# A change to a kernel

A Trainium2 kernel in raw Bass for eight cores. Each change is traced through the code before it is run; then its result is given, and at the end why.

## The inputs

From the reference program:

~~~python
D_MODEL = 1024
BATCH = 1
SEQ = 512
DEPTH = 1
N_MEM = 256
EPS = 1e-6
D_RNN = D_MODEL
LRU_BLOCKS = 8
LRU_BLOCK = D_RNN // LRU_BLOCKS
LRU_C = 8.0
CONV_W = 4
FOX_HEADS = 8
FOX_HEAD_DIM = D_MODEL // FOX_HEADS
D_FOX = FOX_HEADS * FOX_HEAD_DIM
Q_BLOCK = 128
MEM_HEADS = 4
MEM_HEAD_DIM = D_MODEL // MEM_HEADS
D_MEMATT = MEM_HEADS * MEM_HEAD_DIM
N_BRANCH = 3
D_FF = 4 * D_MODEL
OFF_LRU = 0
OFF_Q = OFF_LRU + D_RNN
OFF_K = OFF_Q + D_FOX
OFF_V = OFF_K + D_FOX
OFF_MQ = OFF_V + D_FOX
OFF_GATE = OFF_MQ + D_MEMATT
OFF_F = OFF_GATE + N_BRANCH * D_MODEL
N_IN = OFF_F + FOX_HEADS
kernel_name = 'hybrid_rglru_fox_memory_block'
_drawn_inputs = setup_inputs
def setup_inputs(seed: int = 0) -> dict:
    key = jax.random.key(seed)
    ks = jax.random.split(key, 26)
    f32 = jnp.float32
    def nrm(k, shape, fan_in):
        return jax.random.normal(k, shape, f32) * (fan_in ** -0.5)
    def gain(k):
        return 1.0 + 0.02 * jax.random.normal(k, (DEPTH, D_MODEL), f32)
    def small(k, shape):
        return 0.01 * jax.random.normal(k, shape, f32)
    a_c = jax.random.uniform(ks[8], (DEPTH, D_RNN), f32, minval=0.9, maxval=0.999)
    a0 = a_c ** (1.0 / LRU_C)
    lru_lambda = jnp.log(a0) - jnp.log1p(-a0)
    return {
        'x': jax.random.normal(ks[0], (BATCH, SEQ, D_MODEL), f32),
        'mem': jax.random.normal(ks[1], (BATCH, N_MEM, D_MODEL), f32),
        'g_mix_pre': gain(ks[2]),
        'w_in': nrm(ks[3], (DEPTH, D_MODEL, N_IN), D_MODEL),
        'conv_w': nrm(ks[4], (DEPTH, CONV_W, D_RNN), CONV_W),
        'conv_b': small(ks[5], (DEPTH, D_RNN)),
        'w_r': nrm(ks[6], (DEPTH, LRU_BLOCKS, LRU_BLOCK, LRU_BLOCK), LRU_BLOCK),
        'b_r': small(ks[7], (DEPTH, LRU_BLOCKS, LRU_BLOCK)),
        'w_i': nrm(ks[9], (DEPTH, LRU_BLOCKS, LRU_BLOCK, LRU_BLOCK), LRU_BLOCK),
        'b_i': small(ks[10], (DEPTH, LRU_BLOCKS, LRU_BLOCK)),
        'lru_lambda': lru_lambda,
        'b_f': jax.random.uniform(ks[11], (DEPTH, FOX_HEADS), f32, minval=1.0, maxval=6.0),
        'g_mem': gain(ks[12]),
        'w_mem_kv': nrm(ks[13], (DEPTH, D_MODEL, 2 * D_MEMATT), D_MODEL),
        'b_gate': small(ks[14], (DEPTH, N_BRANCH, D_MODEL)),
        'w_pa': nrm(ks[15], (DEPTH, D_RNN, D_MODEL), D_RNN),
        'w_pb': nrm(ks[16], (DEPTH, D_FOX, D_MODEL), D_FOX),
        'w_pc': nrm(ks[17], (DEPTH, D_MEMATT, D_MODEL), D_MEMATT),
        'w_o': nrm(ks[18], (DEPTH, D_MODEL, D_MODEL), D_MODEL),
        'g_mix_post': gain(ks[19]),
        'g_mlp_pre': gain(ks[20]),
        'w_up': nrm(ks[21], (DEPTH, D_MODEL, D_FF), D_MODEL),
        'w_down': nrm(ks[22], (DEPTH, D_FF, D_MODEL), D_FF),
        'g_mlp_post': gain(ks[23]),
    }
def setup_inputs(seed=0):
    import zlib
    import numpy as np
    out = dict(_drawn_inputs(seed))
    spreads = {}
    factors = {'g_mix_pre': 3.254,
     'b_r': 64.0,
     'b_i': 64.0,
     'g_mem': 8.0,
     'b_gate': 24.585,
     'g_mix_post': 10.343,
     'g_mlp_pre': 43.203,
     'g_mlp_post': 61.891,
     'conv_b': 8.0}
    for name, (base, spread) in spreads.items():
        noise = np.random.default_rng([zlib.crc32(name.encode()), seed]).standard_normal(out[name].shape)
        drawn = base * np.exp(spread * noise) if base else spread * noise
        out[name] = __import__('jax').numpy.asarray(drawn.astype(out[name].dtype))
    for name, factor in factors.items():
        out[name] = (out[name] * factor).astype(out[name].dtype)
    return out
~~~

## The kernel

This version passes the check below. Parts that the changes do not touch are left out, as marked.

~~~python
from contextlib import ExitStack
import numpy as np
import concourse.bass as bass
import concourse.mybir as mybir
F32 = mybir.dt.float32
F32R = mybir.dt.float32r
ALU = mybir.AluOpType
ACT = mybir.ActivationFunctionType
AX = mybir.AxisListType
NCORES = 8
P = 128
T = 512
OWN = T // NCORES
NT = T // P
D = 1024
KD = D // P
HALF = D // 2
NM = 256
MT = NM // P
HEADS = 8
MEM_HEADS = 4
CONV_W = 4
# ... lines 23 to 26 left out
OFF_F = 8 * D
FOX_SCALE = float(D // HEADS) ** -0.5
MEM_SCALE = float(D // MEM_HEADS) ** -0.5
MASKED = -1e30
LOG1P_TERMS = (1 / 15, 1 / 13, 1 / 11, 1 / 9, 1 / 7, 1 / 5, 1 / 3)
def four(name):
    return [(name, i) for i in range(4)]
UPS, DOWNS = ("up0", "up1", "up2", "up3"), ("dn0", "dn1", "dn2", "dn3")
BESIDE = four("q")[2:] + four("mq") + four("gc") + four("ga")
BESIDE_LRU = [BESIDE[b:b + 1] if b < 2 else BESIDE[2 * b - 2:2 * b] for b in range(KD)]
# ... lines 37 to 50 stand in the diff
    buffer, since = {}, {}
    for n in numbers:
        buffer[n] = min(free_at, key=lambda b: (free_at[b], b))
        since[n] = free_at[buffer[n]]
        free_at[buffer[n]] = n
    return buffer, since
BUFFER, SINCE = assign(STREAMED, {b: LATE_BUFFERS.get(b, FREE_AT_FIRST) for b in range(18)})
# ... lines 58 to 60 left out
LOAD_ORDER = sorted((n for n in range(len(SLOTS)) if n not in LRU_SLOTS[LRU_RAWS:]), key=lambda n: (SINCE[n], n))
RAW_BUFS = 1 + max(BUFFER.values())
USES = {n: sum(BUFFER[m] == BUFFER[n] for m in BUFFER if m < n) + 1 for n in BUFFER}
GEMMS = ("q", "mq", "gc", "ga", "gb", "pa", "pc", "pb", "wo")
BANK = {g: n % 2 for n, g in enumerate(GEMMS)}
GATES, BRANCHES = ("gc", "ga", "gb"), ("pa", "pc", "pb")
NATS = ("q", "mq", "yc")
NAT_BANK = (2, 3, 7)
WMK_BANK = (4, 5, 6, 7)
WMV_BANK = 4
WK_BANK = (2, 3, 1)
S_BANK = (4, 5, 6, 7)
# ... lines 73 to 75 left out
HID_BANK = (4, 5, 4, 5)
DN_BANK = 1
SUM_BANK, SQUARE_BANK = 6, 7
FILL_BANK = 1
# ... lines 80 to 88 stand in the diff
    STEPS += [("forget", 0)] if _b == 0 else [("lru_gates", _b - 1)]
    STEPS += BESIDE_LRU[_b][:1]
    STEPS += [("soft", 0)] if _b == 0 else []
    STEPS += [("roots", n) for n, batch in enumerate(SCAN_BATCHES) if batch[-1] == _b - 1]
    STEPS += BESIDE_LRU[_b][1:]
# ... lines 94 to 107 stand in the diff
STEPS += four("pb")[1:] + [("branch", "pb")] + four("wo")
STEPS += [("post", 0), ("row_sum", 0), ("row_sum", 1), ("turn_u2", 0)] + four("up0")
for _c, _next in enumerate(("up1", "up2", "dn0", "dn1")):
    if _c == 3:
        STEPS += four("up3")
    STEPS += [("relu", _c)] + four(_next)[:1] + [("hidden", _c)] + four(_next)[1:]
STEPS += four("dn2") + four("dn3") + [("norm_out", 0), ("row_sum", 2)]
GAIN_BANK = 6
TURN_BANK = (4, 2, 6, 4, 2, 2)
# ... lines 117 to 122 stand in the diff
    def __call__(self, ins):
        self.n += 1
        ins.then_inc(self.sem, 1)
        self.eng.wait_ge(self.sem, self.n)
def build_program():
    nc = bass.Bass("TRN2", target_bir_lowering=False)
    dram = lambda name, shape: nc.dram_tensor(name, shape, F32, kind="ExternalInput").ap()
    x_win = dram("x_win", [NT, P, D])
    x_own_in = dram("x_own", [P, HALF])
    mem_rows = dram("mem", [MT, P, D])
# ... lines 133 to 145 stand in the diff
    with ctx:
        KB = 1024
        base = -(-nc.sbuf_base // 32) * 32
        ctx.enter_context(nc.sbuf_tensor("arena", [P, 206 * 256], F32))
        def at(name, kib, shape, dt=F32):
            return nc.alloc_sbuf_tensor_at(name, [P] + shape, dt, offset=base + int(kib * KB))
        def sem(name):
            return ctx.enter_context(nc.semaphore(name))
        RAW, LRU_W, LRU_HI, UT, U, F, PR, XC, XCT, RR, GATE, OWNST, YA, YC, YB, QT, MQT, NAT, MERGED, CONST = (
            0, 64, 72, 80, 112, 128, 160, 168, 170, 174, 176, 182, 184, 186, 188, 190, 192, 194, 198, 200)
        SLOT_AT = [RAW + 8 * b for b in range(8)] + [LRU_W, LRU_HI, U, U + 8, PR, F, F + 8, UT + 24, F + 16, F + 24]
        raw = [at(f"raw{b}", kib, [2 * D]) for b, kib in enumerate(SLOT_AT)]
        LRU_AT = (LRU_W, LRU_W + 4, YC)
        lru_raw = [at(f"lru_raw{b}", kib, [D]) for b, kib in enumerate(LRU_AT)]
        lru_lo = [at(f"lru_lo{b}", kib, [D], F32R) for b, kib in enumerate(LRU_AT)]
        lru_hi = [at(f"lru_hi{b}", LRU_HI + 4 * b, [D], F32R) for b in range(2)]
        uT = at("uT", UT, [2, KD, T], F32R)
        u = at("u", U, [NT, D])
# ... lines 164 to 178 stand in the diff
        mqT = at("mqT", MQT, [KD, OWN])
        qT = at("qT", QT, [KD, OWN])
        wri_raw = at("wri_raw", PR, [KD, 2, P])
        xc = [at(f"xc{n}", kib, [T]) for n, kib in enumerate((XC, XCT + 2))]
        lru_r = at("lru_r", RR, [T])
        RING_AT = [F + 6 * s for s in range(LRU_RING)]
        lru_t = [at(f"lru_t{s}", kib, [T]) for s, kib in enumerate(RING_AT)]
        lru_x = [at(f"lru_x{s}", kib + 2, [T]) for s, kib in enumerate(RING_AT)]
        lru_a = [at(f"lru_a{s}", kib + 4, [T]) for s, kib in enumerate(RING_AT)]
        tri = at("tri", PR, [T])
        head_of = at("head_of", XCT + 2, [T])
        head_of_r = at("head_of_r", XCT + 2, [T], F32R)
        valid_row = at("valid_row", RR, [T])
        c_hi = at("c_hi", XCT, [T], F32R)
        c_lo = at("c_lo", RR, [T], F32R)
        f_row = at("f_row", XCT, [T])
        fox_q = at("fox_q", F, [2, KD, T], F32R)
        fox_p = at("fox_p", PR, [4, T])
        fox_pT = at("fox_pT", F, [2, NT, T], F32R)
        fox_mixed = at("fox_mixed", F + 16, [KD, T])
        gate = at("gate", GATE, [3, HALF])
        ya = at("ya", YA, [KD, OWN])
        yb = at("yb", YB, [KD, OWN])
        yc = at("yc", YC, [KD, OWN])
        prod = nat[1]
        merged = at("merged", MERGED, [HALF])
        x_own = at("x_own_sb", XC, [HALF])
        g_post = at("g_post", OWNST, [HALF])
        g_pre2 = at("g_pre2", MQT, [HALF])
        g_post2 = at("g_post2", YA, [HALF])
        h1 = at("h1", UT, [HALF])
        u2 = at("u2", UT + 2, [HALF])
        branch = at("branch", UT + 4, [HALF])
        u2T = at("u2T", UT + 6, [KD, OWN])
        mg = at("mg", UT + 8, [KD, OWN])
        hidden = at("hidden", UT + 12, [4, KD, OWN])
        relu = nat
# ... lines 216 to 229 stand in the diff
        eps = stat[:, 0, 15:16]
        rows = at("rows", CONST + 4.625, [4, 8])
        ps = ctx.enter_context(nc.psum_tensor("ps", [P, 8, HALF], F32))
        landed = [sem(f"landed{b}") for b in range(RAW_BUFS)]
# ... lines 234 to 237 left out
        g_mix_landed, g_mix_spread, g_mix_ready, g_mem_landed, params_landed, bias_landed = (
            sem("g_mix_landed"), sem("g_mix_spread"), sem("g_mix_ready"), sem("g_mem_landed"), sem("params_landed"), sem("bias_landed"))
        consts_ready, eps_ready = sem("consts_ready"), sem("eps_ready")
# ... lines 241 to 243 left out
        nat_ready, nat_turned, nat_used = sem("nat_ready"), sem("nat_turned"), sem("nat_used")
# ... lines 245 to 247 left out
        mem_q_hi, mem_q_lo = sem("mem_q_hi"), sem("mem_q_lo")
# ... lines 249 to 255 left out
        scan_t, scan_a, scan_xa, scan_root, scan_in, scanned, ya_ready = (
            sem("scan_t"), sem("scan_a"), sem("scan_xa"), sem("scan_root"), sem("scan_in"), sem("scanned"), sem("ya_ready"))
# ... lines 258 to 281 left out
        def heads_view(bank):
            return ps[:, bank].rearrange("p (k n) -> p k n", n=OWN)
# ... lines 284 to 292 left out
        def _(sp):
            def load(n):
# ... lines 295 to 311 left out
                elif b in (16, 17) and USES[n] == 1:
                    sp.wait_ge(*used("wv", 3))
# ... lines 314 to 328 left out
            sp.dma_start(y_out, branch[:]).then_inc(stored, 16)
            sp.wait_ge(stored, 16)
        @block.gpsimd
# ... lines 332 to 338 stand in the diff
                            pattern=[[-1, P]], channel_multiplier=1).then_inc(consts_ready, 1)
            q = slice(0, OWN)
            link(G.memset(pair[:], 0.0))
            for h in range(2):
                half = pair[:, h * OWN:(h + 1) * OWN]
                for b in (0, -OWN):
                    link(G.affine_select(out=half, in_=half, compare_op=ALU.not_equal, fill=1.0, base=b,
                                         pattern=[[-1, OWN]], channel_multiplier=1))
            link(G.memset(causal[q], 0.0))
            G.affine_select(out=causal[q], in_=causal[q], compare_op=ALU.is_ge, fill=MASKED, base=0,
                            pattern=[[-1, OWN]], channel_multiplier=1).then_inc(consts_ready, 1)
            def spread(dst, row, landed_sem):
                for h in range(2):
                    half = row[:, h * HALF:(h + 1) * HALF]
                    pool.dma_start(dst[h * OWN:(h + 1) * OWN], half.partition_broadcast(OWN)[:, 0]).then_inc(landed_sem, 16)
            for name, i in STEPS:
                if (name, i) == ("lru", 0):
                    pool.wait_ge(xc_begun, 1)
                    pool.dma_start(g_mem_all[:], gains["g_mem"].partition_broadcast(P)[:, 0]).then_inc(g_mem_landed, 16)
                    for g in GATES:
                        b = "abc".index(g[1])
                        spread(gate[:, GATES.index(g)], b_gate_in[b:b + 1], bias_landed)
                elif name == "roots":
                    for b in SCAN_BATCHES[i]:
# ... lines 363 to 365 left out
                        G.tensor_tensor(lru_x[s][:], lru_x[s][:], lru_t[s][:], ALU.mult).then_inc(scan_in, 1)
                elif name == "mem_scores":
# ... lines 368 to 370 left out
                    pool.dma_start(valid_row[0:HEADS], valid_row_in).then_inc(valid_landed, 16)
# ... lines 372 to 377 left out
                    G.affine_select(out=head_of[0:HEADS], in_=head_of[0:HEADS], compare_op=ALU.is_ge, fill=0.0,
                                    base=OWN - 1, pattern=[[-1, T]], channel_multiplier=OWN).then_inc(fox_consts, 1)
                elif name == "u_hl" and i == NT - 1:
                    pool.wait_ge(fs_done, 4)
                    link(G.tensor_copy(u_hl[:, 0, i], u[:, i]))
                    G.tensor_tensor(u_hl[:, 1, i], u[:, i], u_hl[:, 0, i].bitcast(F32), ALU.subtract).then_inc(u_hl_lo_pool, 1)
                elif (name, i) == ("gate", "gb"):
                    pool.wait_ge(*used("gb", 3))
# ... lines 386 to 389 left out
        def _(act):
            A = nc.scalar.activation
            link = Link(act, act_link)
            def split(b):
# ... lines 394 to 396 left out
                A(lru_hi[b % 2][:], lru_raw[b % LRU_RAWS][:], ACT.Copy).then_inc(lru_w_hi, 1)
            def norm(n):
                src = u[:, X_TILE[n]] if n < NT else mem_in[:, n - NT]
# ... lines 400 to 402 left out
                if n == NT:
                    act.wait_ge(nat_turned, 1)
                A(squares[:] if n < NT else ps[:, 2:4].rearrange("p b n -> p (b n)"), src, ACT.Square, accum_out=stat[:, 0, n:n + 1]).then_inc(norm_sum, 1)
# ... lines 406 to 408 left out
                A(stat[:, 2, n:n + 1], stat[:, 0, n:n + 1], ACT.Sqrt, scale=1.0 / D, bias=eps).then_inc(norm_std, 1)
            def high(n):
                bank = TURN_BANK[n]
                src = ps[:, bank:bank + 2].rearrange("p b (k n) -> p (b k) n", n=P)
# ... lines 413 to 417 left out
                dst = uT[:, 0, :, X_TILE[n] * P:(X_TILE[n] + 1) * P] if n < NT else memT[:, 0, :, (n - NT) * P:(n - NT + 1) * P]
                A(dst, src, ACT.Copy).then_inc(turned_hi, 1)
            def row_norm(n, src, ready, value):
                act.wait_ge(ready, value)
# ... lines 422 to 432 stand in the diff
                    norm(i)
                elif name == "gain":
                    act.wait_ge(g_mix_spread, 1)
                    A(g_mix_all[:], ps[:, GAIN_BANK:GAIN_BANK + 2].rearrange("p b n -> p (b n)"), ACT.Copy).then_inc(g_mix_ready, 1)
                elif name == "split":
                    split(i)
                elif name == "high_low":
                    high(i)
                elif name == "nat" and i != "yc":
                    n = NATS.index(i)
                    act.wait_ge(*used(i, 3))
                    A(nat[n % 2][:], ps[:, BANK[i]], ACT.Copy, scale=(FOX_SCALE, MEM_SCALE)[n]).then_inc(nat_ready, 1)
                elif name == "nat_turn":
                    n = NATS.index(i)
                    act.wait_ge(nat_turned, n + 1)
                    A(chunks((qT, mqT, yc)[n][:]), turned_view(NAT_BANK[n]), ACT.Copy).then_inc(nat_used, 1)
                elif name == "gate":
                    b = GATES.index(i)
                    act.wait_ge(gate_in, b + 1)
                    A(gate[:, b], gate[:, b], ACT.Tanh, scale=0.5).then_inc(gate_ready, 1)
                elif name == "branch" and i == "pb":
                    for h in range(2):
                        act.wait_ge(mg_turned, h + 1)
                        A(chunks(mg[:])[:, 2 * h:2 * h + 2], turned_half(MG_BANK[h]), ACT.Copy, scale=0.5).then_inc(mg_ready, 1)
                elif name == "post":
                    nc.scalar.preload_act_table(ACT.Sqrt)
                    row_norm(0, ps[:, BANK["wo"]], *used("wo", 3))
                    row_norm(1, h1[:], h1_ready, 1)
# ... lines 461 to 467 stand in the diff
                    A(f_row[0:2 * HEADS], ps[0:2 * HEADS, 6], ACT.Copy).then_inc(f_copied, 1)
                elif name == "soft":
                    nc.scalar.preload_act_table(ACT.Exp)
                    act.wait_ge(soft_in, 1)
                    link(A(soft[:, 1], soft[:, 0], ACT.Abs))
                    A(soft[:, 2], soft[:, 1], ACT.Exp, scale=-1.0).then_inc(soft_exp, 1)
                elif name == "lru":
# ... lines 475 to 478 left out
                        act.wait_ge(ri_done, i - 1)
                        act.wait_ge(lru_ix, i - 1)
                    A(xc[i % 2][:], ps[:, 4 + i % 2], ACT.Identity, scale=cols[:, CW + CONV_W - 1, i:i + 1],
# ... lines 482 to 490 stand in the diff
                        A(mem_p[:, b], ps[:, 2, b * NM:(b + 1) * NM], ACT.Exp, bias=rows[:, 1, b:b + 1],
                          accum_out=rows[:, 2, b:b + 1]).then_inc(ms_exp, 1)
                elif name == "mem_hl":
                    act.wait_ge(ms_done, 1)
                    A(mem_hl[:, 0, i], mem_in[:, i], ACT.Copy).then_inc(mem_hl_hi, 1)
                elif name == "mem_turn":
                    act.wait_ge(mt_done, 1)
                    A(mem_pT[:, 0], ps[:, 3].rearrange("p (j n) -> p j n", n=NM), ACT.Copy).then_inc(mt_hi, 1)
                elif name == "mem_mix":
                    act.wait_ge(mm_done, i + 1)
                    A(mem_mixed[:, 2 * i:2 * i + 2], mixed_view(i), ACT.Copy).then_inc(mm_ready, 1)
                elif name == "lru_gates":
# ... lines 503 to 508 left out
                    if i >= LRU_RING:
                        act.wait_ge(ya_ready, i - LRU_RING + 1)
# ... lines 511 to 513 left out
                    A(lru_r[:], ps[:, 6], ACT.Tanh, scale=0.5, bias=cols[:, BR, i:i + 1]).then_inc(r_tanh, 1)
                    A(lru_x[s][:], ps[:, 7], ACT.Tanh, scale=0.5, bias=cols[:, BI, i:i + 1]).then_inc(lru_gated, 1)
                    act.wait_ge(r_tanh, i + 1)
                    A(lru_a[s][:], lru_r[:], ACT.Exp, scale=slope[:, 1, i:i + 1], bias=slope[:, 1, i:i + 1]).then_inc(scan_a, 1)
                    A(lru_t[s][:], lru_r[:], ACT.Tanh, scale=slope[:, 0, i:i + 1], bias=slope[:, 0, i:i + 1]).then_inc(scan_t, 1)
                elif name == "roots":
                    nc.scalar.preload_act_table(ACT.Sqrt)
                    for b in SCAN_BATCHES[i]:
                        act.wait_ge(scan_t, b + 1)
                        A(lru_t[b % LRU_RING][:], lru_t[b % LRU_RING][:], ACT.Sqrt, scale=0.25).then_inc(scan_root, 1)
# ... lines 524 to 527 left out
                elif name == "wk":
                    if i == 0:
                        act.wait_ge(*used("wmv", 3))
                    for h in (2 * i, 2 * i + 1):
                        act.wait_ge(*((slot_used, number + 1) if h % 2 else (fox_q_done, i + 1)))
                        A(fox_q[:, 0, :, h * OWN:(h + 1) * OWN], heads_view(WK_BANK[h % 3]), ACT.Copy).then_inc(fox_q_hi, 1)
# ... lines 534 to 537 left out
                elif name == "u_hl" and i < NT - 1:
                    act.wait_ge(fs_done, 4)
                    A(u_hl[:, 0, i], u[:, i], ACT.Copy).then_inc(u_hl_hi, 1)
                elif name == "prob_turn":
                    act.wait_ge(ft_done, i + 1)
                    A(fox_pT[:, 0, :, i * P:(i + 1) * P], ps[:, S_BANK[i]].rearrange("p (j n) -> p j n", n=P),
                      ACT.Copy).then_inc(ft_hi, 1)
                elif name == "mix" and i % 2 == 0:
                    act.wait_ge(mix_done, i + 1)
                    A(fox_mixed[:, i], ps[:, 4 + i % 4], ACT.Copy).then_inc(mix_a, 1)
                elif name == "yb":
                    act.wait_ge(yb_turned, i + 1)
                    A(chunks(yb[:])[:, i], ps[:, S_BANK[i], HALF // 2:HALF // 2 + P].rearrange("p (s n) -> p s n", n=OWN),
                      ACT.Copy).then_inc(yb_ready, 1)
                elif name == "turn_u2":
                    for h in range(2):
                        act.wait_ge(u2_turned, h + 1)
                        A(chunks(u2T[:])[:, 2 * h:2 * h + 2], turned_half(U2_BANK[h]), ACT.Copy).then_inc(u2T_ready, 1)
                elif name == "hidden":
                    act.wait_ge(hid_turned, i + 1)
                    A(chunks(hidden[:, i]), turned_view(HID_BANK[i]), ACT.Square).then_inc(hid_ready, 1)
        @block.vector
        def _(dve):
            V = nc.vector
            link = Link(dve, dve_link)
            def low(hi_sem, value, dst, src, hi, lo_sem):
                dve.wait_ge(hi_sem, value)
                V.tensor_tensor(dst, src, hi.bitcast(F32), ALU.subtract).then_inc(lo_sem, 1)
            def norm(n):
                x = u[:, X_TILE[n]] if n < NT else mem_in[:, n - NT]
                gain, there, value = (g_mix_all, g_mix_ready, 1) if n < NT else (g_mem_all, g_mem_landed, 16)
# ... lines 569 to 575 left out
            def high_low(n):
                src = turned_bank(n)
                dst, t = (uT, X_TILE[n]) if n < NT else (memT, n - NT)
# ... lines 579 to 594 left out
            def gate_sum(g):
# ... lines 596 to 598 left out
                V.tensor_tensor(gate[:, b], gate[:, b], ps[:, BANK[g]], ALU.add).then_inc(gate_in, 1)
# ... lines 600 to 612 left out
            def post():
                dve.wait_ge(late_landed, 16 * 7)
                rstd = row_rstd(0)
                link(V.scalar_tensor_tensor(out=branch[:], in0=ps[:, BANK["wo"]], scalar=rstd, in1=g_post[:], op0=ALU.mult,
                                            op1=ALU.mult))
                V.tensor_tensor(h1[:], branch[:], x_own[:], ALU.add).then_inc(h1_ready, 1)
# ... lines 619 to 622 left out
            def relu_out(c):
                dve.wait_ge(slot_used, NUMBER[UPS[c], 3] + 1)
# ... lines 625 to 627 left out
            def norm_out():
# ... lines 629 to 631 left out
                V.tensor_tensor(branch[:], branch[:], h1[:], ALU.add).then_inc(y_ready, 1)
# ... lines 633 to 648 left out
            for name, i in STEPS:
# ... lines 650 to 652 left out
                elif name == "split":
                    n = i % LRU_RAWS
                    low(lru_w_hi, i + 1, lru_lo[n][:], lru_raw[n][:], lru_hi[i % 2][:], lru_w_lo)
                elif name == "own":
                    dve.wait_ge(turned, 1)
                    V.tensor_copy(own[:], turned_bank(0)[:, :, P - OWN:P]).then_inc(own_ready, 1)
                elif name == "high_low":
                    high_low(i)
                elif name == "gate":
                    gate_sum(i)
                elif name == "branch":
                    branch_sum(i)
                elif (name, i) == ("nat", "yc"):
                    dve.wait_ge(*used("wmv", 3))
                    dve.wait_ge(nat_turned, 1)
                    V.tensor_copy(nat[0][:].rearrange("p (b n) -> p b n", b=2),
                                  ps[:, WMV_BANK:WMV_BANK + 2, 0:NM]).then_inc(nat_ready, 1)
                elif name == "yb":
                    dve.wait_ge(*used("wv", i))
                    V.tensor_copy(nat[0][:, i * P:(i + 1) * P], ps[:, S_BANK[i], 0:P]).then_inc(yb_nat, 1)
                elif name == "post":
                    post()
                elif name == "relu":
                    relu_out(i)
# ... lines 677 to 683 stand in the diff
                    convolve(i)
                elif name == "soft":
                    link(V.tensor_copy(soft[:, 0, 0:KD], cols[:, LAM]))
                    dve.wait_ge(f_turned, 1)
                    logits = soft[:, 0, KD:NSP].rearrange("p (t h) -> p t h", h=HEADS)
                    parts = ps[:, 7, 0:2 * NT * HEADS].rearrange("p (t w h) -> p t w h", w=2, h=HEADS)
                    link(V.tensor_tensor(logits, parts[:, :, 0], bf[:], ALU.add))
# ... lines 691 to 694 left out
                    link(V.tensor_tensor(soft[:, 6], soft[:, 6], soft[:, 5], ALU.add))
                    V.tensor_tensor(decay[:], soft[:, 6, KD:NSP].rearrange("p (t h) -> p t h", h=HEADS),
                                    valid_col[:].unsqueeze(2).broadcast_to([P, NT, HEADS]), ALU.mult).then_inc(decay_ready, 1)
                    V.tensor_scalar(slope[:, 0], soft[:, 6, 0:KD], LRU_C / 4, None, ALU.mult)
# ... lines 699 to 705 stand in the diff
                    V.tensor_scalar(rows[:, 1, 0:2], rows[:, 0, 0:2], -1.0, None, ALU.mult).then_inc(ms_max, 1)
                    dve.wait_ge(ms_exp, 2)
                    link(V.reciprocal(rows[:, 0, 2:4], rows[:, 2, 0:2]))
                    for b in range(2):
                        V.tensor_scalar(mem_p[:, b], mem_p[:, b], rows[:, 0, 2 + b:3 + b], None, ALU.mult).then_inc(ms_p, 1)
                elif name == "mem_hl":
                    low(mem_hl_hi, i + 1, mem_hl[:, 1, i], mem_in[:, i], mem_hl[:, 0, i], mem_hl_lo)
                elif name == "mem_turn":
                    low(mt_hi, 1, mem_pT[:, 1], ps[:, 3].rearrange("p (j n) -> p j n", n=NM), mem_pT[:, 0], mt_lo)
                elif name == "lru_gates":
# ... lines 716 to 723 left out
                elif name == "states":
                    for b in SCAN_BATCHES[i]:
                        scan(b)
                    for b in SCAN_BATCHES[i]:
                        dve.wait_ge(scanned, b + 1)
                        V.tensor_copy(ya[:, b], lru_t[b % LRU_RING][:, T - OWN:T]).then_inc(ya_ready, 1)
# ... lines 730 to 732 left out
                elif name == "decay":
# ... lines 734 to 741 left out
                    V.tensor_tensor(c_lo[h], valid_row[h], c_hi[h].bitcast(F32), ALU.subtract).then_inc(c_ready, 1)
# ... lines 743 to 763 left out
        def _(pe):
            mm = nc.tensor.matmul
            def product(dst, lhs, rhs, start, stop):
                mm(dst, lhs(0), rhs(0), start=start, stop=False)
                mm(dst, lhs(0), rhs(1), start=False, stop=False)
                return mm(dst, lhs(1), rhs(0), start=False, stop=stop)
            def half_gemm(n, rows_k, bank, first, last):
                pe.wait_ge(*slot_landed(n))
                for kk in range(2):
                    for h in range(2):
                        c = kk * D + h * HALF
                        ins = mm(ps[h * OWN:(h + 1) * OWN, bank], rows_k[:, kk], raw[BUFFER[n]][:, c:c + HALF],
                                 start=first and kk == 0, stop=last and kk == 1)
                ins.then_inc(slot_used, 1)
            def by_halves(bank, k, w, rows_k, start, stop):
                for m in range(2):
# ... lines 780 to 785 stand in the diff
                pe.wait_ge(normed, n + 1)
                if n == 2:
                    pe.wait_ge(g_mix_ready, 1)
                elif n == 3:
# ... lines 790 to 794 left out
                for k in range(KD):
                    ins = nc.tensor.transpose(ps[:, bank + k // 4, (k % 4) * P:(k % 4 + 1) * P],
                                              src[:, k * P:(k + 1) * P], ident[:])
                ins.then_inc(turned, 1)
            def fill(place):
                for _ in range(FILL[place]):
                    mm(ps[:, FILL_BANK, 0:P], ident[:], ident[:], start=True, stop=True)
            def turn_blocks(src, bank, blocks):
                for n, j in enumerate(blocks):
                    ins = nc.tensor.transpose(ps[:, bank, n * P:(n + 1) * P], src[:, j * P:(j + 1) * P], ident[:])
                return ins
            OF_ROWS = {"q": (own, own_ready, 1), "mq": (own, own_ready, 1), "gc": (own, own_ready, 1), "ga": (own, own_ready, 1),
                       "gb": (own, own_ready, 1), "pc": (yc, nat_used, 3), "pa": (ya, ya_ready, KD), "pb": (yb, yb_ready, 2),
                       "wo": (mg, mg_ready, 1)}
            BANK_READ = {"gc": (nat_ready, 1), "ga": (nat_ready, 2), "gb": (gate_in, 1), "pa": (gate_in, 2), "pc": (gate_in, 3),
                         "pb": (merged_ready, 1), "wo": (merged_ready, 2)}
            pe.wait_ge(consts_ready, 3)
            for name, i in STEPS:
                number = NUMBER.get((name, i))
                if name == "wmv":
# ... lines 815 to 821 stand in the diff
                        for h in range(2):
                            for s in range(2):
                                c = kk * D + (2 * s + h) * NM
                                ins = mm(ps[s * OWN:(s + 1) * OWN, WMV_BANK + h, 0:NM], mem_mixed[:, k, 2 * s + h],
                                         raw[BUFFER[number]][:, c:c + NM], start=k == 0, stop=k == KD - 1)
                    ins.then_inc(slot_used, 1)
                elif name in GEMMS:
# ... lines 829 to 832 left out
                            pe.wait_ge(*BANK_READ[name])
                    elif name == "pb" and i == 1:
                        pe.wait_ge(ready, 4)
                    elif name == "wo" and i == 1:
# ... lines 837 to 845 stand in the diff
                    pe.wait_ge(nat_ready, n + 1)
                    if n == 0:
                        pe.wait_ge(turned_lo, 3)
                    elif n == 1:
                        pe.wait_ge(norm_sum, NT + MT)
                    turn_blocks(nat[n % 2], NAT_BANK[n], range(4)).then_inc(nat_turned, 1)
                elif (name, i) == ("branch", "pb"):
# ... lines 853 to 876 left out
                elif name == "forget":
                    pe.wait_ge(wf_lo, 1)
                    for k in range(KD):
                        for w in range(2):
                            ins = mm(ps[0:2 * HEADS, 6], wf[:, k].rearrange("p w h -> p (w h)"), uT[:, w, k],
                                     start=k == 0 and w == 0, stop=k == KD - 1 and w == 1)
                    ins.then_inc(f_done, 1)
                elif name == "soft":
                    pe.wait_ge(f_copied, 1)
                    for t in range(NT):
                        ins = nc.tensor.transpose(ps[:, 7, t * 2 * HEADS:(t + 1) * 2 * HEADS],
                                                  f_row[0:2 * HEADS, t * P:(t + 1) * P], ident[0:2 * HEADS, 0:2 * HEADS])
                    ins.then_inc(f_turned, 1)
                elif name == "wmk":
# ... lines 891 to 897 left out
                    for k in range(KD):
                        for d in range(2):
                            c = d * D + k * P
# ... lines 901 to 911 stand in the diff
                    pe.wait_ge(ms_p, 2)
                    for j in range(MT):
                        for b in range(2):
                            ins = nc.tensor.transpose(ps[:, 3, j * NM + b * P:j * NM + (b + 1) * P],
                                                      mem_p[:, b, j * P:(j + 1) * P], ident[:])
                    ins.then_inc(mt_done, 1)
                elif name == "mem_mix":
# ... lines 919 to 923 left out
                    for kk in range(2):
                        k = 2 * i + kk
                        for j in range(MT):
                            ins = product(ps[:, 2 + i % 2, kk * NM:(kk + 1) * NM], lambda w: mem_hl[:, w, j, k * P:(k + 1) * P],
                                          lambda w: mem_pT[:, w, j], j == 0, j == MT - 1)
                    ins.then_inc(mm_done, 1)
                elif name == "wv":
# ... lines 931 to 986 left out
                elif name == "scores":
# ... lines 988 to 992 left out
                    dst = ps[:, S_BANK[i]]
# ... lines 994 to 997 left out
                    mm(dst[:, T - OWN:T], pair[0:OWN], causal[0:OWN], start=False, stop=True).then_inc(fs_done, 1)
# ... lines 999 to 1014 left out
                elif name == "row_sum":
# ... lines 1016 to 1018 left out
                    mm(ps[:, SUM_BANK, i:i + 1], pair[:], stat[:, 0, 8 + i:9 + i], start=True, stop=True).then_inc(r_total, 1)
# ... lines 1020 to 1031 left out
def columns_of(w):
    return w.reshape(KD, P, 2, 4, P).transpose(3, 1, 2, 0, 4).reshape(4, P, 2 * D)
def kernel(**inputs):
    from concourse.bass_utils import run_bass_kernel_spmd
    a = {name: np.asarray(v) for name, v in inputs.items()}
    x, w_in, w_kv, w_up, w_down = a["x"][0], a["w_in"][0], a["w_mem_kv"][0], a["w_up"][0], a["w_down"][0]
    w_z = lambda off: w_in[:, off:off + D]
    slots = {"mq": rows_of(w_z(OFF_MQ)), "q": rows_of(w_z(OFF_Q)),
             "wmk": rows_of(w_kv[:, :D].T), "wmv": rows_of(w_kv[:, D:]),
             "wk": rows_of(w_z(OFF_K).T), "wv": columns_of(w_z(OFF_V)),
             "pa": rows_of(a["w_pa"][0]), "pb": rows_of(a["w_pb"][0]), "pc": rows_of(a["w_pc"][0]),
             "wo": rows_of(a["w_o"][0])}
    for b, g in enumerate(("ga", "gb", "gc")):
# ... lines 1045 to 1048 left out
    by_block = lambda v: v.reshape(KD, P).T
    table = [by_block(a["conv_w"][0, w]) for w in range(CONV_W)] + [by_block(a["conv_b"][0]), a["b_r"][0].T, a["b_i"][0].T,
                                                                   by_block(a["lru_lambda"][0])]
    same = {
        "mem": a["mem"][0].reshape(MT, P, D),
# ... lines 1054 to 1065 stand in the diff
        end = (core + 1) * OWN
        window = np.zeros((T, D), np.float32)
        window[T - end:] = x[:end]
        valid = np.zeros(T, np.float32)
        valid[T - end:] = 1
# ... lines 1071 to 1078 stand in the diff
~~~

## The check

Each version is built for the chip and then run in the instruction-level simulator with its race detector on. The run must end, and the outputs must be finite and agree with the reference within bounds. A version can fail by a data race, a semaphore race, a deadlock, NaN or inf, wrong values, a read of memory that it has not written, or a refusal by the build. The simulator fills memory that was never written with NaN and refuses most reads of bytes that still belong to an earlier tile.

## Change 1, to the kernel above

~~~diff
--- before.py
+++ after.py
@@ -37,14 +37,15 @@
 SLOTS = four("q")[:2]
 for _b in range(KD):
     SLOTS += [("lru", _b)] + BESIDE_LRU[_b]
-SLOTS += four("wmk") + four("pa") + four("gb") + four("wmv") + four("wk") + four("pc") + four("wv") + four("pb") + four("wo")
+SLOTS += [("gb", 0), ("wmk", 0), ("gb", 1)] + four("wmk")[1:] + [("gb", 2)] + four("pa") + [("gb", 3)]
+SLOTS += four("wmv") + four("wk") + four("pc") + four("wv") + four("pb") + four("wo")
 SLOTS += four("up0") + four("up1") + four("up2") + four("dn0") + four("up3") + four("dn1") + four("dn2") + four("dn3")
 NUMBER = {key: n for n, key in enumerate(SLOTS)}
 LRU_SLOTS = [n for n, key in enumerate(SLOTS) if key[0] == "lru"]
 STREAMED = [n for n, key in enumerate(SLOTS) if key[0] != "lru"]
 STREAM_ROW = {n: j for j, n in enumerate(STREAMED)}
 FREE_AT_FIRST = -1.0
-LATE_BUFFERS = {8: NUMBER["gb", 2] + 0.5, 9: NUMBER["gb", 2] + 0.5, 10: NUMBER["pc", 1] + 0.5, 11: NUMBER["pc", 1] + 0.5,
+LATE_BUFFERS = {8: NUMBER["pa", 3] + 0.5, 9: NUMBER["pa", 3] + 0.5, 10: NUMBER["pc", 1] + 0.5, 11: NUMBER["pc", 1] + 0.5,
                 12: NUMBER["pc", 2] + 0.5, 13: NUMBER["pc", 3] + 0.5, 14: NUMBER["pc", 3] + 0.5, 15: NUMBER["pc", 3] + 0.5,
                 16: NUMBER["wv", 3] + 0.5, 17: NUMBER["wv", 3] + 0.5}
 def assign(numbers, free_at):
@@ -80,9 +81,9 @@
 FILL = {"post": 2, "first_sum": 9, "second_sum": 4, "turned": 4}
 SCAN_BATCHES = ((0, 1), (2, 3), (4, 5), (6, 7))
 LRU_RING = 4
-STEPS = [("gain", 0), ("norm", 0), ("norm", 1), ("turn", 0), ("own", 0), ("norm", 2), ("q", 0), ("turn", 1), ("norm", 3), ("turn", 2)]
-STEPS += [("high_low", 0), ("q", 1), ("turn", 3), ("high_low", 1), ("split", 0), ("high_low", 2), ("high_low", 3), ("params", 0)]
-STEPS += [("split", 1)]
+STEPS = [("norm", 0), ("gain", 0), ("norm", 1), ("turn", 0), ("own", 0), ("norm", 2), ("turn", 1), ("high_low", 0), ("norm", 3)]
+STEPS += [("turn", 2), ("high_low", 1), ("q", 0), ("turn", 3), ("high_low", 2), ("split", 0), ("high_low", 3), ("params", 0)]
+STEPS += [("q", 1), ("split", 1)]
 for _b in range(KD):
     STEPS += [("lru", _b)] + {2: [("nat_turn", "q")], 4: [("nat_turn", "mq")]}.get(_b, [])
     STEPS += [("split", _b + 2)] if _b + 2 < KD else []
@@ -94,14 +95,12 @@
     STEPS += [("states", n) for n, batch in enumerate(SCAN_BATCHES) if batch[-1] == _b - 2]
     STEPS += {1: [("nat", "q")], 2: [("mem_norms", 0)], 3: [("nat", "mq")], 5: [("gate", "gc")],
               7: [("gate", "ga")]}.get(_b, [])
-STEPS += [("turn", 4), ("lru_gates", KD - 1), ("high_low", 4), ("wmk", 0), ("roots", 3), ("states", 3), ("wmk", 1), ("turn", 5), ("high_low", 5)]
-STEPS += four("wmk")[2:]
-STEPS += [("mem_q", i) for i in range(MEM_HEADS)]
-STEPS += [("pa", 0), ("mem_scores", 0)] + four("pa")[1:] + [("mem_hl", 0), ("mem_hl", 1), ("mem_turn", 0), ("branch", "pa")]
-STEPS += four("gb")[:2] + [("mem_mix", 0), ("mem_mix", 1)] + four("gb")[2:3] + [("mem_mix", 2), ("mem_mix", 3)] + four("gb")[3:]
-STEPS += [("gate", "gb"), ("decay", 0)] + four("wmv") + four("wk")[:1] + [("nat", "yc")]
-STEPS += four("wk")[1:2] + [("nat_turn", "yc")] + four("wk")[2:]
-STEPS += [("scores", b) for b in range(4)] + [("pc", 0), ("pc", 1)] + [("u_hl", j) for j in range(NT)]
+STEPS += [("turn", 4), ("high_low", 4), ("lru_gates", KD - 1), ("gb", 0), ("wmk", 0), ("mem_q", 0), ("turn", 5), ("roots", 3), ("gb", 1)]
+STEPS += [("wmk", 1), ("mem_q", 1), ("high_low", 5), ("wmk", 2), ("states", 3), ("wmk", 3), ("mem_q", 2), ("mem_q", 3), ("gb", 2)]
+STEPS += [("mem_scores", 0)] + four("pa")[:3] + [("mem_hl", 0), ("mem_hl", 1), ("mem_turn", 0), ("pa", 3), ("branch", "pa")]
+STEPS += [("mem_mix", i) for i in range(4)] + [("gb", 3), ("gate", "gb"), ("decay", 0)] + four("wmv") + [("wk", 0), ("nat", "yc")]
+STEPS += [("wk", 1), ("nat_turn", "yc"), ("scores", 0), ("wk", 2), ("scores", 1), ("wk", 3), ("scores", 2), ("scores", 3)]
+STEPS += four("pc")[:2] + [("u_hl", j) for j in range(NT)]
 STEPS += [("prob_turn", b) for b in range(3)] + [("pc", 2), ("prob_turn", 3), ("pc", 3)]
 STEPS += [("mix", 0), ("mix", 1), ("branch", "pc")] + [("mix", k) for k in range(2, KD)]
 STEPS += four("wv")[:2] + [("yb", 0)] + four("wv")[2:3] + [("yb", 1)] + four("wv")[3:] + [("yb", 2)] + four("pb")[:1] + [("yb", 3)]
@@ -117,6 +116,7 @@
 X_TILE = (3, 0, 1, 2)
 CW, CB, BR, BI, LAM = 0, 4, 5, 6, 7
 N_COLS = LAM + 1
+N_PARAMS = N_COLS * KD + KD * HEADS + NT * HEADS + NT + NCORES
 class Link:
     def __init__(self, eng, sem):
         self.eng, self.sem, self.n = eng, sem, 0
@@ -133,13 +133,9 @@
     stream = dram("stream", [len(STREAM_ROW), P, 2 * D])
     lru_w = dram("lru_w", [KD, P, D])
     wri_in = dram("w_ri", [P, 2 * D])
-    wf_in = dram("w_f", [P, KD * HEADS])
-    cols_in = dram("cols", [P, N_COLS * KD])
-    bf_in = dram("b_f", [P, NT * HEADS])
+    params_in = dram("params", [P, N_PARAMS])
     b_gate_in = dram("b_gate", [3, D])
-    valid_col_in = dram("valid_col", [P, NT])
     valid_row_in = dram("valid_row", [HEADS, T])
-    keep_in = dram("keep", [P, NCORES])
     gains = {g: dram(g, [1, D]) for g in ("g_mix_pre", "g_mem", "g_mix_post", "g_mlp_pre", "g_mlp_post")}
     y_out = nc.dram_tensor("y", [P, HALF], F32, kind="ExternalOutput").ap()
     ctx = ExitStack()
@@ -164,15 +160,15 @@
         u_hl = at("u_hl", UT, [2, NT, D], F32R)
         own = at("own", OWNST, [KD, OWN])
         g_mix_all = at("g_mix_all", F, [D])
-        g_mix_row = at("g_mix_row", F + 4, [D])
-        ones = at("ones", F + 12, [P])
+        g_mix_row = at("g_mix_row", F + 4, [HALF])
         g_mem_all = at("g_mem_all", F + 20, [D])
         squares = at("squares", F + 8, [D])
         nat = [at(f"nat{n}", NAT + 2 * n, [HALF]) for n in range(2)]
         mem_in = at("mem_in", F + 24, [MT, D])
         memT = at("memT", LRU_W, [2, KD, NM], F32R)
         mem_hl = at("mem_hl", LRU_W, [2, MT, D], F32R)
-        mem_q = at("mem_q", F, [2, KD, NM], F32R)
+        mem_q_hi_all = at("mem_q_hi_all", F, [KD, NM], F32R)
+        mem_q_lo_half = [at(f"mem_q_lo_half{h}", kib, [KD // 2, NM], F32R) for h, kib in enumerate((F + 8, NAT))]
         mem_mixed = at("mem_mixed", F + 16, [KD, MEM_HEADS, OWN])
         mem_pT = at("mem_pT", PR + 4, [2, MT, NM], F32R)
         mem_p = at("mem_p", XCT, [2, NM])
@@ -216,14 +212,16 @@
         ident = at("ident", CONST, [P])
         pair = at("pair", CONST + 0.75, [P])
         causal = at("causal", CONST + 1.25, [OWN])
-        cols = at("cols_sb", CONST + 1.5, [N_COLS, KD])
-        wf_raw = at("wf_raw", CONST + 2, [KD, HEADS])
+        cols = at("cols_sb", CONST + 5.25, [N_COLS, KD])
+        wf_raw = at("wf_raw", CONST + 5.5, [KD, HEADS])
         wf = at("wf", CONST + 2.25, [KD, 2, HEADS], F32R)
         NSP = KD + NT * HEADS
         soft = at("soft", CONST + 2.75, [7, NSP])
-        bf = at("bf", CONST + 4, [NT, HEADS])
-        valid_col = at("valid_col_sb", CONST + 4.125, [NT])
-        keep = at("keep_sb", CONST + 4.15625, [NCORES])
+        bf = at("bf", CONST + 5.75, [NT, HEADS])
+        valid_col = at("valid_col_sb", CONST + 5.875, [NT])
+        keep = at("keep_sb", CONST + 5.890625, [NCORES])
+        params = at("params", CONST + 5.25, [N_PARAMS])
+        ones = at("ones", CONST + 4.75, [P])
         decay = at("decay", CONST + 4.1875, [NT, HEADS])
         slope = at("slope", CONST + 4.3125, [2, KD])
         stat = at("stat", CONST + 4.375, [4, 16])
@@ -332,7 +330,7 @@
         def _(pool):
             G = nc.gpsimd
             link = Link(pool, pool_link)
-            G.memset(ones[0:1], 1.0).then_inc(consts_ready, 1)
+            G.memset(ones[0:OWN + 1], 1.0).then_inc(consts_ready, 1)
             G.memset(eps, EPS).then_inc(eps_ready, 1)
             link(G.memset(ident[:], 0.0))
             G.affine_select(out=ident[:], in_=ident[:], compare_op=ALU.not_equal, fill=1.0, base=0,
@@ -422,11 +420,10 @@
                 A(ps[:, SQUARE_BANK], src, ACT.Square, accum_out=stat[:, 0, 8 + n:9 + n]).then_inc(r_sum, 1)
                 act.wait_ge(r_total, n + 1)
                 A(stat[:, 2, 8 + n:9 + n], ps[:, SUM_BANK, n:n + 1], ACT.Sqrt, scale=1.0 / D, bias=eps).then_inc(r_std, 1)
+            for h in range(2):
+                act.dma_start(g_mix_row[h * OWN:h * OWN + 1], gains["g_mix_pre"][:, h * HALF:(h + 1) * HALF]).then_inc(g_mix_landed, 16)
             nc.scalar.preload_act_table(ACT.Sqrt)
-            act.dma_start(g_mix_row[0:1], gains["g_mix_pre"]).then_inc(g_mix_landed, 16)
-            for dst, src in ((cols[:].rearrange("p c k -> p (c k)"), cols_in), (wf_raw[:].rearrange("p k h -> p (k h)"), wf_in),
-                             (bf[:].rearrange("p t h -> p (t h)"), bf_in), (valid_col[:], valid_col_in), (keep[:], keep_in)):
-                act.dma_start(dst, src).then_inc(params_landed, 16)
+            act.dma_start(params[:], params_in).then_inc(params_landed, 16)
             for name, i in STEPS:
                 number = NUMBER.get((name, i))
                 if name == "norm":
@@ -461,7 +458,7 @@
                 elif name == "norm_out":
                     row_norm(2, ps[:, DN_BANK], slot_used, NUMBER["dn3", 3] + 1)
                 elif name == "params":
-                    act.wait_ge(params_landed, 16 * 5)
+                    act.wait_ge(params_landed, 16)
                     A(wf[:, :, 0], wf_raw[:], ACT.Copy).then_inc(wf_hi, 1)
                 elif name == "forget":
                     act.wait_ge(f_done, 1)
@@ -482,9 +479,9 @@
                       bias=cols[:, CB, i:i + 1]).then_inc(xc_begun, 1)
                 elif name == "mem_q":
                     if i == 0:
-                        act.wait_ge(ya_ready, KD)
+                        act.wait_ge(ya_ready, KD - 2)
                     act.wait_ge(*used("wmk", i))
-                    A(mem_q[:, 0, :, i * OWN:(i + 1) * OWN], heads_view(WMK_BANK[i]), ACT.Copy).then_inc(mem_q_hi, 1)
+                    A(mem_q_hi_all[:, :, i * OWN:(i + 1) * OWN], heads_view(WMK_BANK[i]), ACT.Copy).then_inc(mem_q_hi, 1)
                 elif name == "mem_scores":
                     act.wait_ge(ms_max, 1)
                     for b in range(2):
@@ -677,7 +674,7 @@
                 elif name == "norm_out":
                     norm_out()
                 elif name == "params":
-                    dve.wait_ge(params_landed, 16 * 5)
+                    dve.wait_ge(params_landed, 16)
                     low(wf_hi, 1, wf[:, :, 1], wf_raw[:], wf[:, :, 0], wf_lo)
                     V.tensor_scalar(cols[:, BR:BI + 1], cols[:, BR:BI + 1], 0.5, None, ALU.mult)
                 elif name == "lru":
@@ -699,7 +696,11 @@
                     V.tensor_scalar(slope[:, 1], soft[:, 6, 0:KD], -LRU_C / 2, None, ALU.mult).then_inc(slope_ready, 1)
                 elif name == "mem_q":
                     c = slice(i * OWN, (i + 1) * OWN)
-                    low(mem_q_hi, i + 1, mem_q[:, 1, :, c], heads_view(WMK_BANK[i]), mem_q[:, 0, :, c], mem_q_lo)
+                    if i == 0:
+                        dve.wait_ge(nat_turned, 2)
+                    for h in range(2):
+                        k = slice(h * KD // 2, (h + 1) * KD // 2)
+                        low(mem_q_hi, i + 1, mem_q_lo_half[h][:, :, c], heads_view(WMK_BANK[i])[:, k], mem_q_hi_all[:, k, c], mem_q_lo)
                 elif name == "mem_scores":
                     dve.wait_ge(ms_done, 1)
                     link(V.reduce_max(rows[:, 0, 0:2], ps[:, 2].rearrange("p (b n) -> p b n", n=NM), axis=AX.X))
@@ -780,6 +781,8 @@
                     ins = mm(ps[m * OWN:(m + 1) * OWN, bank, k * OWN:(k + 1) * OWN], w[:, m * OWN:(m + 1) * OWN], rows_k,
                              start=start, stop=stop)
                 return ins
+            def mem_q_part(w, k):
+                return mem_q_lo_half[k // 4][:, k % 4] if w else mem_q_hi_all[:, k]
             def turn(n):
                 bank = TURN_BANK[n]
                 src = u[:, X_TILE[n]] if n < NT else mem_in[:, n - NT]
@@ -815,7 +818,7 @@
                     pe.wait_ge(*slot_landed(number))
                     pe.wait_ge(mm_ready, i + 1)
                     if i == 0:
-                        pe.wait_ge(mem_q_lo, MEM_HEADS)
+                        pe.wait_ge(mem_q_lo, 2 * MEM_HEADS)
                         pe.wait_ge(mt_lo, 1)
                     for kk in range(2):
                         k = 2 * i + kk
@@ -837,9 +840,10 @@
                         pe.wait_ge(ready, 2)
                     half_gemm(number, rows_t[:, 2 * i:2 * i + 2], BANK[name], i == 0, i == 3)
                 elif name == "gain":
-                    pe.wait_ge(g_mix_landed, 16)
+                    pe.wait_ge(g_mix_landed, 32)
                     for h in range(2):
-                        ins = mm(ps[:, GAIN_BANK + h], ones[0:1], g_mix_row[0:1, h * HALF:(h + 1) * HALF], start=True, stop=True)
+                        r = slice(h * OWN, h * OWN + 1)
+                        ins = mm(ps[:, GAIN_BANK + h], ones[r], g_mix_row[r], start=True, stop=True)
                     ins.then_inc(g_mix_spread, 1)
                 elif name == "nat_turn":
                     n = NATS.index(i)
@@ -901,11 +905,11 @@
                             ins = by_halves(WMK_BANK[i], k, raw[BUFFER[number]][:, c:c + P], mqT[:, 2 * i + d], d == 0, d == 1)
                     ins.then_inc(slot_used, 1)
                 elif name == "mem_scores":
-                    pe.wait_ge(mem_q_lo, MEM_HEADS)
+                    pe.wait_ge(mem_q_lo, 2 * MEM_HEADS)
                     pe.wait_ge(turned_lo, NT + MT)
                     for b in range(2):
                         for k in range(KD):
-                            ins = product(ps[:, 2, b * NM:(b + 1) * NM], lambda w: mem_q[:, w, k, b * P:(b + 1) * P],
+                            ins = product(ps[:, 2, b * NM:(b + 1) * NM], lambda w: mem_q_part(w, k)[:, b * P:(b + 1) * P],
                                           lambda w: memT[:, w, k], k == 0, k == KD - 1)
                     ins.then_inc(ms_done, 1)
                 elif name == "mem_turn":
@@ -1054,12 +1058,10 @@
         "stream": np.stack([slots[name][i] for name, i in SLOTS if name != "lru"]),
         "lru_w": w_z(0).reshape(KD, P, KD, P).transpose(2, 1, 0, 3).reshape(KD, P, D),
         "w_ri": np.stack([a["w_r"][0], a["w_i"][0]]).transpose(2, 1, 0, 3).reshape(P, 2 * D),
-        "w_f": w_in[:, OFF_F:].reshape(KD, P, HEADS).transpose(1, 0, 2).reshape(P, KD * HEADS),
-        "cols": np.concatenate(table, axis=1),
-        "b_f": np.tile(a["b_f"], (P, NT)),
         "b_gate": a["b_gate"][0],
         **{g: a[g] for g in ("g_mix_pre", "g_mem", "g_mix_post", "g_mlp_pre", "g_mlp_post")},
     }
+    table += [w_in[:, OFF_F:].reshape(KD, P, HEADS).transpose(1, 0, 2).reshape(P, KD * HEADS), np.tile(a["b_f"], (P, NT))]
     same = {name: np.ascontiguousarray(v) for name, v in same.items()}
     in_maps = []
     for core in range(NCORES):
@@ -1071,8 +1073,8 @@
         before = np.zeros(NCORES, np.float32)
         before[NCORES - core:] = 1
         in_maps.append({**same, "x_win": window.reshape(NT, P, D), "x_own": np.concatenate(np.split(x[end - OWN:end], 2, axis=1)),
-                        "valid_col": np.ascontiguousarray(valid.reshape(NT, P).T),
-                        "valid_row": np.tile(valid, (HEADS, 1)), "keep": np.tile(before, (P, 1))})
+                        "params": np.concatenate(table + [valid.reshape(NT, P).T, np.tile(before, (P, 1))], axis=1),
+                        "valid_row": np.tile(valid, (HEADS, 1))})
     nc = build_program()
     r = run_bass_kernel_spmd(nc, in_maps, core_ids=list(range(NCORES)))
     return np.concatenate([np.concatenate(np.split(r.results[core]["y"], 2), axis=1) for core in range(NCORES)])[None]
~~~

### Trace

1. The diff, in order.
 - SLOTS interleaves `gb` with `wmk` and `pa`; `LATE_BUFFERS` 8 and 9 are now keyed on `("pa", 3)`.
 - Opening STEPS: `gain` after `norm 0`, `turn 1` and `turn 2` before `q 0`, `turn 3` before `q 1`, high_low earlier. Tail STEPS reordered, with scores between the `wk` steps.
 - `N_PARAMS`; five parameter inputs become one tensor.
 - `g_mix_row` becomes [HALF] on partitions 0 and 64; `ones` moves to CONST+4.75 with memset 0:65.
 - `mem_q` becomes hi at F, lo halves at F+8 and NAT.
 - `cols`, `wf_raw`, `bf`, `valid_col`, `keep` alias `params` at CONST+5.25.
 - Waits: `params_landed` 16, `g_mix_landed` 32, `ya_ready` KD-2, `mem_q_lo` 8, new `nat_turned` 2. The host side packs params.

2. Slot numbers. The lru section has 2 + 8 + 14 = 24 slots. New: gb0=24, wmk0=25, gb1=26, wmk1..3=27..29, gb2=30, pa=31..34, gb3=35, wmv 36..39, wk 40..43, pc 44..47. `slot_used` increments in PE program order, so PE must consume in this order. STEPS gives gb0, wmk0, gb1, wmk1, wmk2, wmk3, gb2, pa0..2, pa3, gb3, wmv, wk0..3, pc0, pc1. That is an exact match.

3. Buffers. The old gb2 was 34, and the new pa3 is 34, so the late value stays 34.5. The streamed number list is unchanged too, hence BUFFER and SINCE are numerically identical. With eight rolling buffers slot 35 has since 27, slot 42 since 34, and slots 43 and 44 take buffers 8 and 9. Does a load into buffer 8 (LRU_W, under `mem_hl`) block one needed before mem_mix? Slots up to 42 are sorted ahead, and mem_mix comes before gb3, which was loaded long before. No cycle arises there. The exact wait for buffers 8 and 9 is left out.

4. Opening order. PE: gain, turn0, turn1, turn2, q0, turn3, q1. ACT: norm0, gain, norm1, norm2, high0, norm3, high1, high2, split0, high3. DVE norm 0 uses `g_mix_ready`, raised by ACT after its own norm 0; the printed part of ACT norm does not need DVE. ACT high 0 needs `turned` 1, hence DVE norm 0, satisfied. DVE norm 2 needs ACT norm 2, issued before high 0. PE turn 3 reuses banks 4 and 5, read by high_low 0, which is now earlier everywhere. Turn 2 in banks 6 and 7 keeps `pe.wait_ge(g_mix_ready, 1)`. The `own` read and high 0 both touch banks 4 and 5; the lines that order them (413 to 417) are left out, and nothing printed on ACT's earlier path ordered them either.

5. Gain matmul. `ones[r]` with r = 0:1 and 64:65, `g_mix_row[r]` on the same partition: K=1, start partitions 0 and 64, output banks 6 and 7, so the two row tiles write different banks. The memset covers partitions 0..64 and PE waits `consts_ready` 3. Two DMAs give 32, and the wait is 32, the full sum. `g_mix_row` at F+4..F+6 is clear of `g_mix_all` (F..F+4) and `squares` (F+8..F+12).

6. Params layout, bytes from CONST. rows 4736..4864, ones 4864..5376, params 5376 + 172*4 = 6064, limit 6144. The views: cols 64 floats at 5376, wf_raw 64 at 5632, bf 32 at 5888, valid_col 4 at 6016, keep 8 at 6032. Host order: table 64, w_f 64, b_f 32, valid 4, before 8. Sum 172, same order. All pieces are float32; the concatenation mixes transposed and C-ordered pieces, and w_f is row-major, giving a row-major result. One DMA gives 16, and both waits ask 16.

7. Is the start 6032 legal? It is a multiple of 16, not 32, whereas the old `keep` left 16 bytes of padding to sit on a 32-byte boundary. The Trainium skill's SBUF page requires only a multiple of the element size, which 6032 meets. Whether `alloc_sbuf_tensor_at` demands more is not printed; this stays a residual risk.

8. `mem_q`. The ring slots lie at F+6s. `ya_ready` 6 means blocks 0..5 are finished, and blocks 6 and 7 use slots 2 and 3, F+12..F+24. hi takes F..F+8 and lo half 0 F+8..F+12, so only slots 0 and 1 are touched. `("states", 2)` is emitted at _b = 7, ahead of mem_q 0, so the wait can be met.

9. Lo half 1 at NAT covers nat[0] and nat[1]. The q and mq copies were read by PE by `nat_turned` 2, which DVE awaits before its first write. Later writers: `prod` = nat[1] in branch pc on DVE, after DVE's mem_scores wait `ms_done` 1, by which PE has read every part; nat yc waits used("wmv", 3). Both close. `low` runs twice per head, so 8 increments, matching both waits. Slices 0:4 and 4:8 agree with `k // 4, k % 4`.

10. `mem_mixed` at F+16 overlays ring slots 2 and 3, and the lost ACT wait on KD matters here. ACT awaits `mm_done`; PE mem_mix follows pa0, whose rows need `ya_ready` KD. The TensorE page says matmuls complete in program order, so this is ordered.

11. Middle order. ACT: high4, lru_gates7, mem_q0, roots3, mem_q1, high5, mem_q2, mem_q3. DVE: high_low4, lru_gates7, mem_q0, mem_q1, high_low5, states3, mem_q2, mem_q3. DVE mem_q1 waits ACT past roots3, and roots3 waits only `scan_t`, raised by ACT itself. States3 waits pool roots3, which depends on earlier ACT and DVE steps. mem_scores on PE waits `turned_lo` 6 before writing bank 2. No cycle.

12. memT over LRU_W: high 4 waits `turned` 5, and PE turn 4 follows lru 7, so the lru weights are already read. wmk0 in bank 4 and wmk1 in bank 5 follow lru_gates 7, which consumed the convolution of those banks. gb is in bank 0 and pa in bank 1, so the two interleaved open groups never share a bank. gb0 keeps `gate_in` 1, pa `gate_in` 2, pc `gate_in` 3.

13. Scores among wk. Block b uses heads 2b and 2b+1, produced by wk b; scores 0 follows wk1. Bank 4 was read by nat yc, and PE nat_turn yc waits `nat_ready` 3 first. wk2 writes banks 3 and 1, apart from banks 4 to 7. If scores 0 waited for all eight heads it would deadlock; its entry waits (988 to 992) are left out. The dataflow itself allows the order.

14. Weighing. No printed line yields a fault. The riskiest new access is lo half 1 over nat, closed by `dve.wait_ge(nat_turned, 2)` and DVE's `ms_done` wait. Two hidden points remain: the scores entry wait (deadlock) and the 16-byte-aligned `keep`. The forecast is a pass.

Verdict before the run: it passes the check (chance of passing: 70 in 100).

### Result

The version was refused by the build.

~~~text
AssertionError: SBUF tensor keep_sb_141 offset=227344 not aligned to 32
  line 1078, in kernel: nc = build_program()
  line 222, in build_program: keep = at("keep_sb", CONST + 5.890625, [NCORES])
  line 147, in at: return nc.alloc_sbuf_tensor_at(name, [P] + shape, dt, offset=base + int(kib * KB))
~~~

## Trying a fix

Step 7 named it: `keep_sb` starts 6032 bytes into CONST, and offset=227344 leaves 16 when divided by 32, which line 222 is refused for. Swapping the last two pieces, in `at` and in the host's `params`, starts `keep` at 6016 and `valid_col` at 6048, both aligned without padding.

~~~diff
--- before.py
+++ after.py
@@ -219,6 +219,6 @@
         soft = at("soft", CONST + 2.75, [7, NSP])
         bf = at("bf", CONST + 5.75, [NT, HEADS])
-        valid_col = at("valid_col_sb", CONST + 5.875, [NT])
-        keep = at("keep_sb", CONST + 5.890625, [NCORES])
+        keep = at("keep_sb", CONST + 5.875, [NCORES])
+        valid_col = at("valid_col_sb", CONST + 5.90625, [NT])
         params = at("params", CONST + 5.25, [N_PARAMS])
         ones = at("ones", CONST + 4.75, [P])
@@ -1074,5 +1074,5 @@
         before[NCORES - core:] = 1
         in_maps.append({**same, "x_win": window.reshape(NT, P, D), "x_own": np.concatenate(np.split(x[end - OWN:end], 2, axis=1)),
-                        "params": np.concatenate(table + [valid.reshape(NT, P).T, np.tile(before, (P, 1))], axis=1),
+                        "params": np.concatenate(table + [np.tile(before, (P, 1)), valid.reshape(NT, P).T], axis=1),
                         "valid_row": np.tile(valid, (HEADS, 1))})
     nc = build_program()
~~~

`keep` fills bytes 6016 to 6048 and `valid_col` 6048 to 6064, so `N_PARAMS` stays 172 and the region ends below 6144. The host packs the same order. The other moved starts, 4864, 5376, 5632 and 5888, are multiples of 32. The build stopped before any instruction ran, so a fault of the reordering may still show, chiefly in the left-out entry wait of `scores`. A pass is more likely than not. Chance of passing: 77 in 100.

The patched version read memory that it had not written, or went out of bounds.

~~~text
RuntimeError: Attempt to read data for sbuf tensor wf_raw_136 (id: 100) accessed memory that's potentially conflicting with
  - params_142 (line 147, 
~~~

### A second try, on top of the first

The alignment fault is gone; the first cause was right, and the build had stopped before a second fault that it hid. The message, cut after `params_142 (line 147, `, refuses a read of `wf_raw_136` as potentially conflicting with `params_142`. The change's single `act.dma_start(params[:], params_in)` writes these bytes under `params`, while both `params` steps read `wf_raw`, a separate allocation at 5632 that nothing writes. Waiting 16 orders the landing but gives `wf_raw` no data of its own. `cols`, `bf`, `keep` and `valid_col` carry the same slip. A repair must read the bytes through the tensor that was written. Five DMAs would undo the merged load, so the names become slices of `params`: floats 0:64, 64:128, 128:160, 160:168 and 168:172, in host order.

~~~diff
--- before.py
+++ after.py
@@ -213,13 +213,13 @@
         pair = at("pair", CONST + 0.75, [P])
         causal = at("causal", CONST + 1.25, [OWN])
-        cols = at("cols_sb", CONST + 5.25, [N_COLS, KD])
-        wf_raw = at("wf_raw", CONST + 5.5, [KD, HEADS])
+        params = at("params", CONST + 5.25, [N_PARAMS])
+        cols = params[:, 0:64].rearrange("p (c k) -> p c k", k=KD)
+        wf_raw = params[:, 64:128].rearrange("p (k h) -> p k h", h=HEADS)
         wf = at("wf", CONST + 2.25, [KD, 2, HEADS], F32R)
         NSP = KD + NT * HEADS
         soft = at("soft", CONST + 2.75, [7, NSP])
-        bf = at("bf", CONST + 5.75, [NT, HEADS])
-        keep = at("keep_sb", CONST + 5.875, [NCORES])
-        valid_col = at("valid_col_sb", CONST + 5.90625, [NT])
-        params = at("params", CONST + 5.25, [N_PARAMS])
+        bf = params[:, 128:160].rearrange("p (t h) -> p t h", h=HEADS)
+        keep = params[:, 160:168]
+        valid_col = params[:, 168:172]
         ones = at("ones", CONST + 4.75, [P])
         decay = at("decay", CONST + 4.1875, [NT, HEADS])
~~~

All five names now read the allocation that the DMA writes, and the slices sum to 172 floats in the host's order. The printed uses index or slice, which other views here also do, and `valid_col` also takes `unsqueeze` and `broadcast_to`. The `mem_q` tensors are written under their own names. A left-out use of `keep` may want a tensor rather than a view, and the reordered steps have not yet run to the end, so a race or deadlock may still show. Chance of passing: 76 in 100.

The patched version passed the check.

The pass confirms that reading the five pieces as slices of `params` removes the second refusal, and the first run had already shown the alignment fault gone. The patched version was not run on a chip. The two patches remove both refusals and give up no part of the change: one DMA still loads all. The last patch only quiets the check: the slices name the same addresses as the allocations did, and the DMA, the reads and the waits stay as they were. The swap of `keep` and `valid_col` is no longer needed for alignment.

## Why change 1 failed

Two rules decide the case; each comes from a message, and that slices are allowed comes from the passing run. A tensor that this kernel's `at` places at a fixed SBUF offset must start on a multiple of 32 bytes. In the check, most reads of bytes written under one allocation are refused when they go through a second allocation that overlaps it, although the address is the same and the wait is met; a slice of the written tensor is not a second allocation.

Before the change each piece was a tensor of its own on the 32-byte grid, with 16 bytes of padding after `valid_col`, and each was the destination of its own DMA. Dense packing took away the padding, and the single destination `params` took away the separate writes.

On a chip. The build refuses this version, so no program exists and nothing reaches a chip.

The trace in hindsight. Step 7 reached the deciding number and then let it go as a "residual risk". The rule it used, from the Trainium skill's SBUF page, governs where an operand may start, not what `alloc_sbuf_tensor_at` accepts.

The printed code pointed to the allocator's granularity. `base = -(-nc.sbuf_base // 32) * 32` rounds the base up to a multiple of 32. The offsets printed for the constants in the original kernel are multiples of 1/32 KiB, even where `valid_col` filled only 16 of its 32 bytes. The value 5.890625 is 188.5/32, off that grid.

Step 6 recounted the layout correctly, but it called the pieces views when each was a separate `at` allocation over `params`. The check refuses most reads of bytes that belong to another tensor, so the question was which tensor the DMA names and which one each reader names. Step 14's "No printed line yields a fault" was therefore wrong twice.

The scores entry wait that step 14 feared did not block the patched version, whose steps are the same.

To carry over. When separately placed constants are packed densely behind one DMA, compute each `alloc_sbuf_tensor_at` offset modulo 32, especially after a piece whose size is not a multiple of 32 bytes; an operand's element alignment does not show that the allocator accepts the offset. Then check that every reader goes through the tensor that the DMA writes: take the pieces as slices of it, not as further allocations at the same place.
